# A change to a kernel

A Trainium2 kernel in raw Bass. Each change is traced through the code before it is run; then its result is given, and at the end why.

## The inputs

From the reference program:

~~~python
D_MODEL = 1024
BATCH = 1
SEQ = 256
DEPTH = 2
MEM_LEN = 256
HG_HEADS = 8
HG_KDIM = 128
HG_VDIM = 128
HG_QK_W = HG_HEADS * HG_KDIM
HG_WIDTH = HG_HEADS * HG_VDIM
HG_CHUNK = 64
MLA_HEADS = 8
MLA_NOPE = 64
MLA_ROPE = 32
MLA_VDIM = 64
MLA_WIDTH = MLA_HEADS * MLA_VDIM
MLA_Q_RANK = 256
MLA_KV_RANK = 128
ROPE_THETA = 10000.0
Q_BLOCK = 128
MEM_HEADS = 4
MEM_HDIM = 128
MEM_WIDTH = MEM_HEADS * MEM_HDIM
MIX_WIDTH = HG_WIDTH + MLA_WIDTH + MEM_WIDTH
IN_SIZES = (HG_QK_W, HG_QK_W, HG_WIDTH, HG_WIDTH,
            MLA_Q_RANK, MLA_KV_RANK, MLA_ROPE, MLA_WIDTH,
            MEM_WIDTH, MEM_WIDTH)
IN_WIDTH = sum(IN_SIZES)
IN_OFFSETS = tuple(int(v) for v in np.cumsum(IN_SIZES)[:-1])
DEEPNORM_ALPHA = (2 * DEPTH) ** 0.25
DEEPNORM_BETA = (8 * DEPTH) ** -0.25
RMS_EPS = 1e-6
LN_EPS = 1e-5
NEG_BIG = -1e30
DEPTH_2 = 1
MIX_WIDTH_2 = D_MODEL
ATTN_WIDTH = MIX_WIDTH_2 // 2
POOL_WIDTH = MIX_WIDTH_2 - ATTN_WIDTH
N_HEADS = 8
HEAD_DIM = ATTN_WIDTH // N_HEADS
def setup_inputs(seed=0):
    out = dict(first_inputs(seed))
    for name, value in second_inputs(seed + 1).items():
        if name != "x":
            out[name + "_2"] = value
    return out
def setup_inputs(seed=0):
    import zlib
    import numpy as np
    out = dict(_drawn_inputs(seed))
    spreads = {}
    factors = {'mem': 5.214,
     'hgrn_lb_logits': 3.47,
     'hgrn_out_norm': 7.725,
     'mla_q_norm': 8.0,
     'mla_kv_norm': 8.0,
     'w_mla_uq': 3.646,
     'w_mla_uk': 4.003,
     'w_mla_uv': 2.78,
     'w_mem_k': 5.885,
     'w_mem_v': 5.088,
     'b_ada_2': 4.083,
     'norm1_g_2': 3.833,
     'norm2_g_2': 2.785}
    for name, (base, spread) in spreads.items():
        noise = np.random.default_rng([zlib.crc32(name.encode()), seed]).standard_normal(out[name].shape)
        drawn = base * np.exp(spread * noise) if base else spread * noise
        out[name] = __import__('jax').numpy.asarray(drawn.astype(out[name].dtype))
    for name, factor in factors.items():
        out[name] = (out[name] * factor).astype(out[name].dtype)
    return out
~~~

## The kernel

This version passes the check below. Parts that the changes do not touch are left out, as marked.

~~~python
import numpy as np
P = 128
D_MODEL = 1024
T = 256
TT = T // P
DC = D_MODEL // P
DEPTH = 2
HG_HEADS = 8
GH = HG_HEADS // 2
MLA_HEADS, NOPE, ROPE, MLA_V = 8, 64, 32, 64
Q_RANK = 256
MEM_HEADS = 4
# ... lines 13 to 17 left out
COLS = 512
RING = 3
# ... lines 20 to 26 left out
EARLY_SLOT, EARLY_UNTIL = N_SLOTS, 24
N_DIAG = 8
N_SPLIT = 2
IN_UNITS = [("G0", 3072), ("G1", 3584), ("GM", 4512), ("GE", 5536), ("F0", 1024), ("F1", 1536),
            ("Q0", 0), ("Q1", 512), ("C", 4096), ("I0", 2048), ("I1", 2560), ("MQ", 5024)]
B2 = DEPTH
N_MOD = 6
# ... lines 34 to 45 stand in the diff
            W22 E3t K0au W23 W24 W25 K0bu K1bu W26 EU0 W27 W28 W29 W30 W31 Hu K20 W32 K21 W33 W35 W36 W37 W41 K22 W42
# ... lines 47 to 53 stand in the diff
    E1t W9 OMu W10 W12 K1bt W13 W14 W15 W16 T2 W17 W18 Zu W19 W20 E2t W22 E3t W24 W25 K0bu W26 W27 W28 W29 W30 W31
# ... lines 55 to 62 stand in the diff
    D54 D55 Rt4 D56 Rt5 XP4 D57 D60 D61 D68 Rt6 GT4 D69 D70 D72 D73 Rt7 D74 D75 D76 D78 D79 D80 XP5 GT5 D81 D83 D85
    Ru0 D88 Ru1 D92 Ru2 D96 Ru3 D100 XP6 D108 GT6 D110 Ru4 D114 Ru5 D118 Ru6 D122 Ru7 D126 XP7 D136 GT7 D140 FS0
    D156 FN0 D256 FS1 FN1"""
def pe_tasks():
    out, loads, pieces = [], 0, 0
    for text in PE_ORDER:
        tasks = []
        for task in text.split():
            if task == "LD":
                task, loads = f"LD{loads}", loads + 1
            if task == "AD":
                task, pieces = f"AD{pieces}", pieces + 1
# ... lines 75 to 79 left out
ONE_SLOT = {"MK", "MV", "F0", "F1", "Q0", "Q1", "G0", "G1", "GM", "GE", "I0", "I1", "MQ",
            "BQ", "BK", "BV", "BU", "K0", "K1", "K2", "K3"}
PARTS = "abctuvw"
def unit_of(task):
    if task in ("J3", "J1"):
        return {"J3": "I1", "J1": "I0"}[task]
    known = task[:2] in ONE_SLOT or output_unit(task[:2])
    return task[:2] if known else "UP" if task == "UQ" else None
# ... lines 88 to 91 left out
OUT_UNITS = [list(dict.fromkeys(task[:2] for task in tasks if output_unit(task[:2]))) for tasks in TASKS]
def stream():
    out, loads = [], []
    for l, tasks in enumerate(TASKS):
        for task in tasks:
            name = task[0] if task[0] == "C" else unit_of(task)
            if task[:2] == "LD":
# ... lines 99 to 103 left out
STREAM, LOADS = stream()
UNIT = {key: n for n, key in enumerate(STREAM)}
def level_blocks(m):
    half = 2 ** (m - 1)
# ... lines 108 to 110 left out
def big_uses():
    out, uses, turn = {}, [0, 0], 0
    for l, name in STREAM:
        if name == OUT_UNITS[l][0]:
            out[l, "OUT"] = tuple(uses)
            uses = [uses[0] + 1, uses[1] + 1]
            turn = 0
# ... lines 118 to 124 stand in the diff
            if name in ("K1", "K2", "K3"):
                turn = 1
            out[l, name] = (turn, uses[turn])
            uses[turn] += 1
            turn = 1 - turn
    return out
BIG = big_uses()
# ... lines 132 to 134 left out
UP_W = UQ_W + 2 * 512
# ... lines 136 to 138 left out
def bank_uses(l, task):
# ... lines 140 to 147 left out
    if l == B2 and task[0] == "Y":
        return [("AO", (1, 5).index(int(task[1:])))] if task in ("Y1", "Y5") else []
    if task[:2] == "AD" or task in ("VEC", "SK", "N", "KR"):
        return [(task,)]
    if task == "UQ":
        return [(task, j) for j in range(4)]
    if task == "UK":
        return [(task, j) for j in range(2)]
    if task == "UV":
        return [("UV", t) for t in range(TT)]
# ... lines 158 to 165 left out
EXPERT_PARTS = [(0, 0, 1), (0, 1, 2), (0, 2, 4), (0, 4, 6), (0, 6, 8), (1, 0, 4), (1, 4, 8)]
def part_starts():
    return {tile * PICKS + first * TOPK: n + 1 for n, (tile, first, last) in enumerate(EXPERT_PARTS)}
BANK_FIXED = {("PT", 3): 3, ("AO", 1): 2, ("PT", 4): 3, ("PT", 5): 3}
def bank_index():
    out, n, uses, turn = {}, 0, [0, 0, 0, 0], 0
# ... lines 172 to 174 left out
    for l in range(DEPTH + 1):
        few = False
        for task in TASKS[l]:
            few = few or (l == B2 and task == "Zt")
            if l == B2 and task == "Y2":
                use((l, ("AO", 1)), BANK_FIXED["AO", 1])
            for key in bank_uses(l, task):
# ... lines 182 to 187 left out
                elif few:
                    use((l, key), turn % 2)
                    turn += 1
# ... lines 191 to 243 left out
def build(nc, d, out):
# ... lines 245 to 253 left out
    with ExitStack() as ctx:
        def sb(name, shape, dt=f32):
            return ctx.enter_context(nc.sbuf_tensor(name, shape, dt))
# ... lines 257 to 259 left out
        home = sb("home", [P, DC * COLS])
# ... lines 261 to 266 left out
        modc = sb("modc", [P, N_MOD, DC])
# ... lines 268 to 273 left out
        xT = sb("xT", [P, DC, T])
        memT = sb("memT", [P, DC, T])
        ring = sb("ring", [P, RING, DC * COLS])
# ... lines 277 to 282 left out
        hv = sb("hv", [P, TT, D_MODEL])
# ... lines 284 to 352 left out
        pj = [ctx.enter_context(nc.psum_tensor(f"pj{i}", [P, 1024], f32)) for i in range(2)]
# ... lines 354 to 356 left out
        def sem(name):
            if name not in made:
                made[name] = ctx.enter_context(nc.semaphore(name))
            return made[name]
# ... lines 361 to 366 left out
        def after(eng, name, l, i=0):
            eng.wait_ge(sem(name), l * PER[name] + i + 1)
        GATE_OF = {name: n for n, name in enumerate(t for t in ACT_ORDER.split() if t in ("G0", "G1", "GM", "GE"))}
        def bank_of(key):
            return bank[BANK[key][1]]
        def mod_key(j):
            return next((l, (f"AD{j}",)) for l in range(DEPTH) if (l, (f"AD{j}",)) in BANK)
# ... lines 374 to 389 left out
        def value_blocks(l):
            return [ring[:, UNIT[l, name] % RING, :].rearrange("p (c n) -> p c n", c=DC)[:, half:half + DC // 2, :]
                    for half in (0, DC // 2) for name in ("I0", "I1")]
        def x_blocks():
            return [xT[:, half:half + DC // 2, t * P:(t + 1) * P] for t in range(TT) for half in (0, DC // 2)]
        def ring_loads(n):
            return 16 * (n // RING + 1)
        def unit_done(eng, l, name):
            eng.wait_ge(sem("unit_done"), UNIT[l, name] + 1)
# ... lines 399 to 412 left out
        def _(sp):
            def load(dst, src, name="consts_load"):
                sp.dma_start(dst, src).then_inc(sem(name), 16)
            MEM_HALF = DC // 2 * T
# ... lines 417 to 420 left out
            def weights(n):
# ... lines 422 to 435 left out
                if n >= RING:
                    sp.wait_ge(sem("unit_done"), n - RING + 1)
                slot, first, width = n % RING, 0, UP_W if STREAM[n][1] == "UP" else DC * COLS
                if n == 0:
                    first = width // 2
# ... lines 441 to 444 left out
                load(ring[:, slot, first:width], d["units"][n, :, first:width], f"ring_load{slot}")
# ... lines 446 to 464 left out
            for l in range(DEPTH + 1):
                units = [name for k, name in LOADS if k == l]
                for name in units:
                    if name[:2] == "LD":
# ... lines 469 to 483 left out
                    if name == units[3] and l == B2:
# ... lines 485 to 487 left out
                        for row, c in ((row_gate1, 2), (row_gate2, 5)):
                            load(row, mod_rows[c * DC:(c + 1) * DC, :].rearrange("(o c) p -> o (c p)", o=1)
# ... lines 490 to 508 left out
        def _(pool):
            g = nc.gpsimd
            do = steps(pool, "pool_step")
            def sums_of_blocks(l):
                x11, x12, x21, x22 = x_blocks()
                s1, s2, s3, s4 = [sums_of_x[:, k, :, :] for k in range(4)]
                if l:
                    after(pool, "xT_ready", l - 1, 3)
                    unit_done(pool, l - 1, "I0")
                else:
                    pool.wait_ge(sem("xT_load"), 16)
                do(g.tensor_tensor(s1, x21, x22, ALU.add))
# ... lines 521 to 540 stand in the diff
                if piece == 2:
                    sums_of_blocks(l)
                if piece == 4:
                    sums_of_values(l, False)
                if piece == 5:
                    sums_of_values(l, True)
                pool.wait_ge(sem("mod_load"), 16 * (j + 1))
# ... lines 548 to 551 left out
                for c in range(1, DC):
                    do(g.tensor_scalar(mod_w[:, c, :], mod_w[:, c, :], silu_c[:, c:c + 1], None, ALU.mult))
                    do(g.tensor_tensor(part, part, mod_w[:, c, :], ALU.add), "mod_partial" if c == DC - 1 else None)
# ... lines 555 to 564 left out
            do(g.tensor_tensor(mixed, mixed, uT, ALU.subtract), "pool_mixed")
# ... lines 566 to 568 left out
            for n in range(ROWS):
# ... lines 570 to 575 left out
                elif k in (0, 1):
                    unit_done(pool, B2, "K1")
                elif k in (2, 3):
                    pool.wait_ge(sem("y2_ready"), 2)
                elif k in (4, 5):
                    unit_done(pool, B2, OUT_UNITS[B2][-1])
# ... lines 582 to 585 left out
                elif k > 6:
                    unit_done(pool, B2, ("O1", "O1", "K2", "K2", "K0", "K0", "K3", "E7", "K3", "K3")[k - 7])
# ... lines 588 to 605 left out
        def _(pe):
            def last(ins, name="bank_filled"):
                ins.then_inc(sem(name), 1)
            def transposes(key, pairs):
                bank_empty(pe, key)
                for dst, src in pairs:
                    ins = nc.tensor.transpose(dst, src, eye[:, :])
# ... lines 613 to 617 left out
            def channel_major(l, name, act, width=COLS, part="", some=None):
# ... lines 619 to 622 left out
                s, use = BIG[l, name]
                first = P if part == "u" else 0
# ... lines 625 to 630 left out
                for m in columns:
                    n = min(P, width - m)
                    if n == 32:
                        for c in range(DC):
                            k = 32 * (c % 4)
                            ins = nc.tensor.matmul(pj[s][k:k + 32, 2 * m:2 * m + T], ring[:, slot, c * COLS + m:c * COLS + m + 32],
# ... lines 637 to 640 left out
                    chunks = range(DC)
                    if split and m == COLS - P:
                        chunks = chunks[DC // 2:] if part == "c" else chunks[:DC // 2]
                    for c in chunks:
                        at = m * DC + c * P if UNIT[l, name] == 0 else c * COLS + m
                        if UNIT[l, name] == 0 and m == 0 and c % (DC // 2) == 0:
                            pe.wait_ge(sem(f"mem_load{2 * c // DC}"), 16)
                            pe.wait_ge(sem(f"first_load{2 * c // DC}"), 16)
                        ins = nc.tensor.matmul(pj[s][0:n, 2 * m + first:2 * m + stop], ring[:, slot, at:at + n],
                                               act[:, c, first:stop], start=(c == 0), stop=(c == DC - 1))
                if part in ("", "c", "u") or (part == "b" and not split):
                    last(ins, "unit_done")
                return ins
            def token_major(l, name, act, part=""):
                slot = loaded(l, name)
                w = ring[:, slot, :].rearrange("p (c n) -> p c n", c=DC)
                s, use = BIG[l, name]
                if use and part != "b":
                    pe.wait_ge(sem(f"pj_free{s}"), use)
                for t in {"": range(TT), "a": (0,), "b": (1,)}[part]:
                    for c in range(DC):
                        ins = nc.tensor.matmul(pj[s][:, t * COLS:(t + 1) * COLS], act[:, c, t * P:(t + 1) * P],
                                               w[:, c, :], start=(c == 0), stop=(c == DC - 1))
                if part in ("", "b"):
                    last(ins, "unit_done")
            pe.wait_ge(sem("ones_ready"), 1)
            for k in range(WARM):
                nc.tensor.matmul(pj[1][:, 0:P], ones_mean[:, :], ones_mean[:, :], start=True, stop=True)
            def output_product(l, name, tiles=range(TT), halves=range(2)):
                j = int(name[1:])
                first, stop = name == OUT_UNITS[l][0], name == OUT_UNITS[l][-1]
                if first:
                    for s in tiles:
                        pe.wait_ge(sem(f"pj_free{s}"), BIG[l, "OUT"][s])
                slot = loaded(l, name)
                w = ring[:, slot, :].rearrange("p (c n) -> p c n", c=4)
                for t in tiles:
                    for n in halves:
                        for c in range(4):
                            ins = nc.tensor.matmul(
                                pj[t][:, n * 512:(n + 1) * 512], yT[:, 4 * j + c, t * P:(t + 1) * P],
                                w[:, c, n * 512:(n + 1) * 512],
                                start=(first and c == 0), stop=(stop and c == 3))
# ... lines 684 to 687 left out
                if t == TT - 1 and halves[-1] == 1:
                    last(ins, "unit_done")
# ... lines 690 to 750 left out
                    h, s = (own[n // 2], n % 2) if t else (own[n], 0)
                    c = h // 2 - own[0] // 2
                    ins = nc.tensor.matmul(bank_of(key)[64 * (h % 2):64 * (h % 2) + 64, c * P:(c + 1) * P],
                                           vM[:, s, h * 64:(h + 1) * 64], pT_of[i % 2][:, n * P:(n + 1) * P],
                                           start=(s == 0), stop=(s == t))
                last(ins)
            def values_product(l, task):
# ... lines 758 to 773 stand in the diff
                    pe.wait_ge(sem("j_copied1"), l + 1)
                elif k == 7:
                    pe.wait_ge(sem("j_weights3"), l + 1)
                    pe.wait_ge(sem("j_seen2"), l + 1)
                elif k == 4:
                    pe.wait_ge(sem("j_weights4"), l + 1)
                    pe.wait_ge(sem("j_seen6"), l + 1)
                rows, w, dst = {3: (s4, w22, a1), 1: (x11, w11, a0), 5: (s1, w12, b0), 2: (x12, w21, b1),
                                6: (s2, w22, a0), 7: (s3, w11, b1), 4: (x22, w21, a0)}[k]
                for c in range(DC // 2):
                    ins = nc.tensor.matmul(dst, rows[:, c, :], w[:, c, :], start=(c == 0), stop=(c == DC // 2 - 1))
                if k in (6, 4):
                    last(ins, "unit_done")
                elif k != 5:
                    last(ins, f"j_product{k}")
            def level(l, g, m):
                after(pe, "lvl_ready", l, 8 * g + m - 1)
                Q = big[:, m % 3, :].rearrange("p (h t) -> p h t", t=T)
                K = big[:, 0, :].rearrange("p (h t) -> p h t", t=T) if m == 1 else Q
                for j in range(2 if m < 8 else 1):
                    key = (l, ("L", g, m, j))
                    bank_empty(pe, key)
# ... lines 796 to 806 left out
            def readout(l, n):
# ... lines 808 to 813 left out
                for k in range(2):
                    hd = 2 * i + k
                    c = (GH * g + hd) * P
                    v = [hv[:, t, c:c + P] for t in range(TT)]
# ... lines 818 to 837 left out
            for l in range(DEPTH):
                for task in TASKS[l]:
# ... lines 840 to 843 left out
                    elif task[0] == "C":
# ... lines 845 to 848 left out
                        channel_major(l, "C", xT, 416, task[1:])
                    elif name in ("G0", "G1", "GM", "GE", "F0", "F1", "Q0", "Q1", "MQ"):
                        channel_major(l, name, xT, COLS, part)
                    elif task[0] == "J":
# ... lines 853 to 855 left out
                    elif task == "VEC":
                        pe.wait_ge(sem("eye_load"), 16)
                        pe.wait_ge(sem("consts_load"), 16 * N_CONST)
                        transposes((0, ("VEC",)), [(bank_of((0, ("VEC",)))[:, 0:P], vec_rows)])
                        pe.wait_ge(sem("ones_ready"), 1)
                    elif name == "MV":
# ... lines 862 to 864 left out
                    elif name == "AD":
# ... lines 866 to 876 left out
                    elif task == "N":
                        key = (l, ("N",))
# ... lines 879 to 884 left out
                    elif task == "KR":
                        key = (l, ("KR",))
# ... lines 887 to 892 left out
                    elif task == "UQ":
                        w_uq, w_uk, w_uv = up_weights(loaded(l, "UP"))
                        after(pe, "c_normed", l)
                        for j in range(4):
                            key = (l, ("UQ", j))
# ... lines 898 to 904 left out
                    elif task == "UK":
                        w_uq, w_uk, w_uv = up_weights(loaded(l, "UP"))
                        for j in range(2):
                            key = (l, ("UK", j))
# ... lines 909 to 914 left out
                    elif task == "UV":
                        w_uq, w_uk, w_uv = up_weights(loaded(l, "UP"))
                        for t in range(TT):
                            key = (l, ("UV", t))
# ... lines 919 to 922 left out
                        pe.sem_inc(sem("unit_done"), 1)
# ... lines 924 to 933 left out
            def expert_queries(name, columns, tiles):
                if name in ("K1", "K2", "K3"):
# ... lines 936 to 938 left out
                    w = [rows.rearrange("p (c n) -> p c n", c=DC // 2)[:, c, :] for rows in homes for c in range(DC // 2)]
# ... lines 940 to 943 left out
                first, stop = tiles[0] * P, tiles[-1] * P + P
# ... lines 945 to 1100 left out
        def _(act):
# ... lines 1102 to 1105 left out
            def small_tables():
# ... lines 1107 to 1112 left out
                do(a.activation(silu_c, vec[:, V_C:V_C + DC], ACT.Silu), "silu_c")
                log_exp_tables()
            def freed(l, name):
                s, use = BIG[l, name]
                return f"pj_free{s}", use + 1
            def transposed_x(l, task, chunks=range(4), scale=None, shift=None):
                for j in chunks:
# ... lines 1120 to 1122 left out
                    dst = xT[:, c0:c0 + 4, t * P:(t + 1) * P]
                    src = bank_of(key)[:, :].rearrange("p (c n) -> p c n", c=4)
                    if scale is None:
                        do(a.copy(dst, src), *bank_free(key))
                    else:
                        for c in range(4):
                            do(a.activation(dst[:, c, :], src[:, c, :], ACT.Identity, scale=scale[:, c0 + c:c0 + c + 1],
                                            bias=shift[:, c0 + c:c0 + c + 1]), *(bank_free(key) if c == 3 else ()))
                    act.sem_inc(sem("xT_ready"), 1)
# ... lines 1132 to 1140 left out
            def weights_transposed(l, i):
                key = (l, ("PT", i))
                bank_filled(act, key)
                do(a.copy(pT[:, i % 2, :, :].rearrange("p a t -> p (a t)"), bank_of(key)[:, :]), *bank_free(key))
                act.sem_inc(sem("pt_ready"), 1)
            def row_norm(src, t, e, scale, sums, done, shift=0.0, spare=sm[:, :, :, :].rearrange("p a b t -> p (a b t)")):
# ... lines 1147 to 1149 left out
                do(a.activation(stat[:, 12 + t:13 + t], stat[:, 12 + t:13 + t], ACT.Exp, scale=-0.5), done)
            for l in range(DEPTH):
                for task in (ACT_HEAD[l] + " " + ACT_ORDER).split():
                    if (l, task) in BIG and task != "OUT":
                        s, _ = BIG[l, task]
                    if task == "X":
                        transposed_x(l, "X", (2, 3))
                    elif task == "VEC":
                        if l == 0:
                            small_tables()
                    elif task in ("G0", "G1", "GM", "GE"):
                        g = ("G0", "G1", "GM", "GE").index(task)
                        if l and GATE_OF[task] == 0:
                            unit_done(act, l - 1, OUT_UNITS[l - 1][-1])
                        unit_done(act, l, task)
                        do(a.activation(yT[:, 4 * g:4 * g + 4, :].rearrange("p a t -> p (a t)"), pj[s][:, :], ACT.Silu),
                           *freed(l, task))
                        act.sem_inc(sem("gates"), 1)
# ... lines 1168 to 1180 left out
                    elif task in ("Q0", "Q1"):
                        q = int(task[1])
                        unit_done(act, l, task)
                        do(a.copy(qT[:, 4 * q:4 * q + 4, :].rearrange("p a t -> p (a t)"), pj[s][:, :]), *freed(l, task))
                        act.sem_inc(sem("q_ready"), 1)
                    elif task == "C":
                        unit_done(act, l, task)
                        do(a.copy(flat(cT), pj[s][:, :]), *freed(l, task))
                        act.sem_inc(sem("c_ready"), 1)
# ... lines 1190 to 1197 left out
                    elif task == "N":
                        key = (l, ("N",))
# ... lines 1200 to 1204 left out
                    elif task == "KR":
# ... lines 1206 to 1209 left out
                    elif task == "UQ":
                        for j in range(4):
                            key = (l, ("UQ", j))
                            bank_filled(act, key)
                            do(a.copy(qM[:, 2 * j:2 * j + 2, :].rearrange("p a t -> p (a t)"), bank_of(key)[:, :]),
                               *bank_free(key))
                            act.sem_inc(sem("uq_ready"), 1)
                    elif task == "UK":
                        for j in range(2):
                            key = (l, ("UK", j))
                            bank_filled(act, key)
                            for k in range(2):
                                do(a.copy(kM[0:64, 4 * j + k:4 * j + k + 3:2, :],
                                          bank_of(key)[64 * k:64 * k + 64, :].rearrange("p (h t) -> p h t", t=T)),
                                   *(bank_free(key) if k else ()))
                                act.sem_inc(sem("uk_ready"), 1)
                    elif task == "UV":
                        for t in range(TT):
                            key = (l, ("UV", t))
                            bank_filled(act, key)
                            do(a.copy(vM[:, t, :], bank_of(key)[:, :]), *bank_free(key))
# ... lines 1231 to 1237 stand in the diff
                        do(a.copy(dst[:, :, :].rearrange("p a t -> p (a t)"), pj[s][:, :]), *freed(l, task))
                        act.sem_inc(sem(done), 1)
                    elif task[0] == "S":
                        exps(l, int(task[1:]))
                    elif task[0] == "P":
                        weights_transposed(l, int(task[1:]))
                    elif task[:2] == "HN":
# ... lines 1245 to 1269 left out
            def top_exp(part):
                t, first, last = EXPERT_PARTS[part - 1]
                act.wait_ge(sem("top_centred"), part)
                do(a.activation(top_val[:, t, first:last], top_val[:, t, first:last], ACT.Exp), "top_exp")
# ... lines 1274 to 1278 left out
            def expert_weights(first, last):
                n0 = first
                while n0 < last:
                    t, j = n0 // PICKS, n0 % PICKS
                    size = min(1 if n0 >= ROWS - 4 else 2 if n0 < 16 or n0 >= ROWS - 16 else 4, last - n0, TOPK - j % TOPK)
                    part = next(p for p, (u, a0, a1) in enumerate(EXPERT_PARTS) if u == t and a0 <= j // TOPK < a1)
# ... lines 1285 to 1314 left out
            for task in ACT_LAST.split():
# ... lines 1316 to 1320 left out
                elif name in ("Ht", "Hu"):
                    t = "tu".index(task[1])
                    for j in range(2):
                        key = (l, ("H", 2 * t + j))
                        bank_filled(act, key)
                        do(a.copy(normed[:, t, j * COLS:(j + 1) * COLS], bank_of(key)[:, :]), *bank_free(key))
                        act.sem_inc(sem("h2_ready"), 1)
                elif task == "MT":
                    key = (l, ("MT",))
                    bank_filled(act, key)
                    do(a.copy(mod_turned, bank_of(key)[0:N_MOD * DC, 0:P]), *bank_free(key))
                    act.sem_inc(sem("mod_turned"), 1)
                elif task in ("BU", "BK", "BV"):
                    s, _ = BIG[l, task]
                    unit_done(act, l, task)
                    dst = {"BK": k2, "BV": v2[:, :, :], "BU": uT}[task].rearrange("p a t -> p (a t)")
                    do(a.copy(dst, pj[s][:, :]), *freed(l, task))
                    act.sem_inc(sem({"BK": "k2_ready", "BV": "v2_ready", "BU": "uT_ready"}[task]), 1)
                elif name == "BQ":
                    s, _ = BIG[l, "BQ"]
                    half = "ab".index(task[2])
                    if half:
                        unit_done(act, l, "BQ")
# ... lines 1344 to 1346 left out
                    do(a.mul(q2.rearrange("p a t -> p (a t)")[:, c], pj[s][:, c], HD2 ** -0.5),
                       *(freed(l, "BQ") if half else ()))
                    act.sem_inc(sem("q2_ready"), 1)
                elif task == "SK":
                    key = (l, ("SK",))
                    bank_filled(act, key)
                    do(a.copy(flat(sq)[:, 512:768], bank_of(key)[:, 0:2 * P]), *bank_free(key))
                    act.sem_inc(sem("skT_ready"), 1)
# ... lines 1355 to 1362 left out
                elif task[0] == "P":
# ... lines 1364 to 1366 left out
                    do(a.copy(turned_rows[i if i < 2 else 2 + i % 2], bank_of(key)[:, :]), *bank_free(key))
                    act.sem_inc(sem("turned2"), 1)
# ... lines 1369 to 1372 left out
                elif task in ("K0at", "K0bt", "K1bt"):
                    s, _ = BIG[l, name]
                    act.wait_ge(sem("queries_split"), SPLIT_OF[task] + 1)
                    j, m = 4 * int(task[1]), slice(0, 4) if task[1] == "1" else slice(0, 2) if task[2] == "a" else slice(2, 4)
                    do(a.copy(yT[:, j + m.start:j + m.stop, 0:P], rows(pj[s], m, (0,))))
                    act.sem_inc(sem("peer_q"), 1)
                elif task in ("K0bu", "K1bu"):
                    s, _ = BIG[l, name]
                    unit_done(act, l, name)
                    j = 4 * int(task[1])
                    do(a.copy(yT[:, j:j + 4, P:T], rows(pj[s], slice(0, 4), (1,))), *freed(l, name))
                    act.sem_inc(sem("peer_q"), 1)
                elif task[0] == "K":
                    s, _ = BIG[l, name]
                    unit_done(act, l, name)
                    j = 4 * (int(task[1]) % 2)
                    do(a.copy(yT[:, j:j + 4, :].rearrange("p a t -> p (a t)"), pj[s][:, :]), *freed(l, name))
                    act.sem_inc(sem("peer_q"), 1)
                elif task[0] == "E":
# ... lines 1392 to 1403 left out
                    else:
                        i = int(task[1])
                        do(a.copy(first_scores[i], bank_of(key)[:, 0:T]))
                        do(a.copy(later_scores[:, i, :], bank_of(key)[:, T:2 * T]), *bank_free(key))
                    act.sem_inc(sem("sub_scores"), 1)
# ... lines 1409 to 1417 left out
        def _(dve):
# ... lines 1419 to 1425 left out
            bank_filled(dve, (0, ("VEC",)))
            do(v.tensor_copy(vec[:, :], bank_of((0, ("VEC",)))[:, 0:104]), *bank_free((0, ("VEC",))))
            dve.sem_inc(sem("vec_ready"), 1)
# ... lines 1429 to 1435 left out
            do(v.tensor_scalar(turns, turns, MAGIC, None, ALU.subtract))
# ... lines 1437 to 1450 left out
            do(v.tensor_tensor(lbt[:, 1, :], l0, lbt[:, 0, :], ALU.subtract))
            do(v.tensor_tensor(lbt[:, 2, :], l1, lbt[:, 0, :], ALU.subtract), "lb_centred")
# ... lines 1453 to 1456 left out
            do(v.tensor_tensor(lower[:, 0, 0, :], lbt[:, 1, :], lbt[:, 1, :], ALU.subtract))
            do(v.tensor_tensor(lower[:, 1, 0, :], lbt[:, 1, :], lbt[:, 2, :], ALU.add))
            do(v.tensor_tensor(lower[:, 1, 0, :], lower[:, 1, 0, :], lbt[:, 1, :], ALU.subtract))
# ... lines 1460 to 1469 left out
            def refine_row(t, sums, mean, e, done):
# ... lines 1471 to 1473 left out
                dve.wait_ge(sem(done[0]), done[1])
# ... lines 1475 to 1481 left out
            def level_views(g, m):
# ... lines 1483 to 1491 left out
                b0, b1 = split(wide(b[:, s, :]))
                w0, w1 = split(big[:, m % 3, :])
                return (b0, b1, w0, w1, split(wide(kT[:, s, :]))[0], split(wide(qT[:, s, :]))[1],
                        b0[:, :, n - 1:n].to_broadcast([P, GH * T // (2 * n), n]))
# ... lines 1496 to 1503 left out
            def scale_gain(c, gain, done=None):
                do(v.scalar_tensor_tensor(out=modc[:, c, :], in0=modc[:, c, :], scalar=1.0,
                                          in1=vec[:, gain:gain + DC], op0=ALU.add, op1=ALU.mult), done)
# ... lines 1507 to 1510 left out
            def scaled_rows(task, t, scale, shift):
# ... lines 1512 to 1517 left out
                dve.sem_inc(sem("xT_ready"), 1)
# ... lines 1519 to 1526 left out
            for l in range(DEPTH):
                for task in DVE_ORDER.split():
                    if task in ("F0", "F1"):
                        q = int(task[1])
                        s, use = BIG[l, task]
                        unit_done(dve, l, task)
                        do(v.tensor_scalar(wide(b[:, GH * q:GH * (q + 1), :]), pj[s][:, :], -44.0, None, ALU.max),
                           f"pj_free{s}", use + 1)
                        dve.sem_inc(sem("fz"), 1)
                    elif task == "AD":
                        modulation(pieces)
                        pieces += 1
                    elif task[:2] == "FP":
# ... lines 1540 to 1547 left out
                        do(v.tensor_tensor(big[:, 2, :], big[:, 1, :], big[:, 2, :], ALU.subtract))
                        sums = wide(b[:, s, :])
                        for n in range(GH * TT):
                            seg = big[:, 2, n * P:(n + 1) * P]
                            do(v.tensor_tensor_scan(sums[:, n * P:(n + 1) * P], seg, seg, 0.0, ALU.add, ALU.bypass))
                    elif task[0] == "J":
                        c11, c12, c21, c22 = [hv[:, t, half * COLS:(half + 1) * COLS] for t in range(TT) for half in range(2)]
# ... lines 1555 to 1573 stand in the diff
                        if m >= 3:
                            bank_filled(dve, (l, ("L", g, max(m - 3, 1), 1)))
                        b0, b1, w0, w1, _, _, mid = level_views(g, m)
                        do(v.tensor_tensor(big[:, 0, 1:GH * T:2] if m == 1 else w0, mid, b1 if m == 1 else b0, ALU.subtract))
                        if m == 8:
                            do(v.tensor_copy(w1, b1), "lvl_sub")
                        else:
                            do(v.tensor_tensor(w1, b1, mid, ALU.subtract), "lvl_sub")
# ... lines 1582 to 1596 left out
                    elif task[0] == "L" and task[1:].isdigit():
# ... lines 1598 to 1600 left out
                        for j in range(2 if m < 8 else 1):
# ... lines 1602 to 1604 left out
                            dst = tri[:, 2 * j:2 * j + 2, 0:3:2, :]
                            square = [P, 2, TT, P]
                            if m < 8:
                                mask = level_mask[:, m - 1, :].unsqueeze(1).unsqueeze(1).to_broadcast(square)
                                do(v.copy_predicated(dst, mask, B), *bank_free(key))
# ... lines 1610 to 1612 left out
                        dve.sem_inc(sem("blended"), 1)
                    elif task == "N":
                        after(dve, "c_rstd", l)
                        B = bank_of((l, ("N",)))
                        refine(rstd[:, 0, :], B[:, 0:T], RMS_EPS, sm[:, 0, 0, :], P / Q_RANK)
                        refine(rstd[:, 1, :], B[:, T:2 * T], RMS_EPS, sm[:, 0, 0, :], 1.0, bank_free((l, ("N",))))
# ... lines 1619 to 1623 left out
                    elif task == "KR":
                        key = (l, ("KR",))
# ... lines 1626 to 1658 left out
                    elif task[0] == "Y":
# ... lines 1660 to 1662 left out
                        if i in (0, N_MLA):
                            after(dve, "gates", l, GATE_OF["GE" if i else "GM"])
# ... lines 1665 to 1672 left out
                        dve.sem_inc(sem("y_att"), 1)
# ... lines 1674 to 1689 left out
                    elif task == "LN":
# ... lines 1691 to 1693 left out
                        for t in range(TT):
# ... lines 1695 to 1699 left out
                            for half in range(2):
                                c = slice(half * COLS, (half + 1) * COLS)
                                if t and half:
                                    unit_done(dve, l, OUT_UNITS[l][-1])
                                else:
                                    after(dve, "out_part", l, 2 * t + half)
                                do(v.scalar_tensor_tensor(out=x[:, t, c], in0=x[:, t, c], scalar=ALPHA, in1=pj[t][:, c],
                                                          op0=ALU.mult, op1=ALU.add, accum_out=sums[:, half:half + 1]),
                                   *((f"pj_free{t}", BIG[l, "OUT"][t] + 1) if half else ()))
# ... lines 1709 to 1813 left out
            def centre(part):
                t, first, last = EXPERT_PARTS[part - 1]
# ... lines 1816 to 1819 left out
            def gates_of(part):
                t, first, last = EXPERT_PARTS[part - 1]
# ... lines 1822 to 1858 left out
            for task in DVE_LAST.split():
# ... lines 1860 to 1883 left out
                elif name == "PL":
# ... lines 1885 to 1892 left out
                    dve.sem_inc(sem("pool_out"), 1)
                elif task in ("Y1", "Y5"):
# ... lines 1895 to 1899 left out
                    dve.sem_inc(sem("y2_ready"), 1)
# ... lines 1901 to 1990 left out
~~~

## The check

Each version is built for the chip and then run in the instruction-level simulator with its race detector on. The run must end, and the outputs must be finite and agree with the reference within bounds. A version can fail by a data race, a semaphore race, a deadlock, NaN or inf, wrong values, a read of memory that it has not written, or a refusal by the build. The simulator fills memory that was never written with NaN and refuses most reads of bytes that still belong to an earlier tile.

## Change 1, to the kernel above

~~~diff
--- before.py
+++ after.py
@@ -34,12 +34,10 @@
 MOD_COLS = 256
 N_MOD_PIECES = N_MOD * D_MODEL // MOD_COLS
 PE_ORDER = ["""MKa MKb C VEC F0 N Q0 LD UQ KR F1a UK LD UV S0 F1b L01 S1 L02 AD S2 GMa P0 AD GMb Y0 L03 Q1a L04 Q1b S3
-            P1 L05 Y1 LD AD J3 J1 P2 LD L06 LD S4 S5 P3 J5 J2 Y2 AD Y3 AD P4 J6 J7 Y4 L07 P5 J4 G0a L08 LD Y5 LD AD G0b MQ LD
-            AD HO0 S6 HO1 HN0 L11 GEa AD P6 S7 GEb S8 HN1 L12 LD MV Y6 L13 P7 P8 S9 L14 Y7 G1a G1b P9 Y8 AD L15 LD L16
+            P1 L05 Y1 LD AD J3 J1 P2 LD L06 LD S4 S5 P3 J5 J2 Y2 AD Y3 P4 J6 J7 Y4 L07 P5 J4 G0a L08 Y5 AD G0b MQ LD LD AD HO0 S6 HO1 HN0 L11 GEa LD AD P6 S7 GEb S8 HN1 L12 MV LD AD Y6 L13 P7 P8 S9 L14 Y7 G1a G1b P9 Y8 AD L15 LD L16
             O0t L17 Y9 O0u LD L18 O2t HO2 HO3 AD HN2 AD O2u LD HN3 O3t AD O1t O3u O1u""",
             """MKa Xt MKb Xu MKc C F0 N Q0 LD UQ KR F1a UK LD UV S0 F1b L01 S1 L02 AD S2 GMa P0 AD GMb Y0 L03 Q1a L04 Q1b S3
-            P1 L05 Y1 LD AD J3 J1 P2 LD L06 LD S4 S5 P3 J5 J2 Y2 AD Y3 AD P4 J6 J7 Y4 L07 P5 J4 G0a L08 LD Y5 LD AD G0b MQ LD
-            AD HO0 S6 HO1 HN0 L11 GEa AD P6 S7 GEb S8 HN1 L12 LD MV Y6 L13 P7 P8 S9 L14 Y7 G1a G1b P9 Y8 AD L15 LD L16
+            P1 L05 Y1 LD AD J3 J1 P2 LD L06 LD S4 S5 P3 J5 J2 Y2 AD Y3 P4 J6 J7 Y4 L07 P5 J4 G0a L08 Y5 AD G0b MQ LD LD AD HO0 S6 HO1 HN0 L11 GEa LD AD P6 S7 GEb S8 HN1 L12 MV LD AD Y6 L13 P7 P8 S9 L14 Y7 G1a G1b P9 Y8 AD L15 LD L16
             O0t L17 Y9 O0u LD L18 O2t HO2 HO3 AD HN2 AD O2u LD HN3 O3t AD O1t O3u O1u""",
             """Xt BUt BKt Xu MT BUu BKu BQa BQb SK S0 S1 BVa S2 PL0 PL1 BVb P0 P1 S3 S4 Y0 S5 Y1 O1t P2 O0t P3 O1v Zt Y2 P4
             K0at Y3 E0t P5 Y4 Y5 Ht O1w O0v O0w K0bt W1 W2 E1t W3 W5 W6 W8 K1at K1bt W11 W14 W16 Zu W18 E2t W19 K1au W20
@@ -47,7 +45,7 @@
             W44 W45 K23 EU1 W46 W47 W48 W49 E4 E5 W50 K30 W51 W53 K31 W55 W56 K32 K33 W58 E6 W60 W65 W66 W67 W68 W69 E7
             W256"""]
 ACT_HEAD = ["MK", "X MK"]
-ACT_ORDER = """C VEC N FP0 Q0 UQ KR UK UV Le01 S0 Le02 S1 Le03 P0 GM S2 Le04 Le05 P1 S3 Q1 Le06 JA P2 P3 S4 Le07 S5 P4
+ACT_ORDER = """C VEC N FP0 Q0 UQ KR UK UV Le01 S0 Le02 S1 Le03 P0 GM S2 Le04 Le05 P1 S3 Le06 JA P2 Q1 P3 S4 Le07 S5 P4
     Le08 P5 FP1 G0 Le11 Le12 MQ HO0 S6 HN0 HO1 Le13 S7 P6 Le14 S8 GE HN1 MV P7 P8 Le15 S9 Le16 P9 Le17 G1
     Le18 HO2 HN2 HO3 HN3 LN"""
 ACT_LAST = """Xu BU BK BQa BQb SK S0 S1 MT S2 BV P0 P1 S3 S4 P2 S5 OMta OMtb P3 Zt K0at P4 P5 E0t Ht T1 W3 K0bt W5 W6 W7 W8
@@ -55,8 +53,8 @@
     EU0 T3 K1bu W32 W33 W35 Hu W38 W39 W40 W41 W43 W44 W47 W48 W49 EU1 W50 W51 K23 E4 W52 E5 W53 W54 W56 W57 K33 W58
     W59 W60 T4 W61 W63 W64 E6 W65 W69 W70 W71 E7 W73 W78 W79 T5 W102 T6 W130 T7 W148 FN0 W256 FN1"""
 DVE_ORDER = """F0 N FP0 R0 R1 R2 R3 Da01 KR Da02 S0 Db01 P0 Db02 L01 S1 Da03 L02 AD Db03 Da04 F1 AD S2 Da05 L03 Da06
-    Db04 Y0 L04 P1 Db05 Da07 S3 Db06 Y1 AD L05 P2 P3 L06 S4 P4 S5 JC Y2 AD P5 Db07 Y3 Da08 AD JU JV Y4 Db08 L07 JW Y5 L08
-    FP1 Da11 Da12 AD Db11 AD HO0 S6 L11 P6 HO1 HN0 Da13 Db12 Db13 S7 AD Da14 S8 P7 P8 HN1 Db14 L12 Y6 L13
+    Db04 Y0 L04 P1 Db05 Da07 S3 Db06 Y1 AD L05 P2 P3 L06 S4 P4 S5 JC Y2 AD P5 Db07 Y3 Da08 JU JV Y4 Db08 L07 JW Y5 L08
+    FP1 Da11 Da12 AD Db11 AD HO0 S6 L11 P6 HO1 HN0 Da13 Db12 Db13 S7 AD Da14 S8 P7 P8 HN1 Db14 L12 AD Y6 L13
     Da15 Da16 S9 Da17 P9 Y7 Db15 Db16 L14 Y8 AD L15 L16 Db17 L17 Da18 Db18 L18 Y9 HO2 AD HO3 HN2 AD HN3 AD LN"""
 DVE_LAST = """Xu S0 S1 S2 PL0 PL1 N0 N1 S3 N2 S4 S5 N3 N4 Y1 N5 OMt NMt Zt Ra Y5 Rt0 XP1 GT1 D1 D3 D6 OMu D7 D8 D9 Rt1 D10 D11
     D12 XP2 D14 D16 NMu D17 GT2 D19 D20 Zu D21 D23 Rt2 D24 D25 Rt3 D27 XP3 D28 D31 D34 D36 GT3 D37 D45 D47 D51 D53
@@ -118,7 +116,7 @@
         elif name == "I1":
             out[l, "J"] = tuple(uses)
             uses = [uses[0] + 1, uses[1] + 1]
-            turn = 1
+            turn = 0
         elif name == "I0":
             pass
         elif name in ONE_SLOT or name == "C":
@@ -521,20 +519,24 @@
                 do(g.tensor_tensor(s2, s1, x11, ALU.subtract))
                 do(g.tensor_tensor(s3, x11, x21, ALU.subtract))
                 do(g.tensor_tensor(s4, x12, s2, ALU.subtract), "x_sums")
+            def in_chunks(dst, first, second, done):
+                for c in range(DC // 2):
+                    do(g.tensor_tensor(dst[:, c, :], first[:, c, :], second[:, c, :], ALU.subtract),
+                       done if c == DC // 2 - 1 else None)
             def sums_of_values(l, last):
                 w11, w12, w21, w22 = value_blocks(l)
                 if last:
                     pool.wait_ge(sem("j_product2"), l + 1)
-                    do(g.tensor_tensor(w21, w21, w22, ALU.subtract), "j_weights4")
+                    in_chunks(w21, w21, w22, "j_weights4")
                     return
                 for name in ("I1", "I0"):
                     n = UNIT[l, name]
                     pool.wait_ge(sem(f"ring_load{n % RING}"), ring_loads(n))
-                do(g.tensor_tensor(w12, w12, w11, ALU.subtract), "j_weights1")
+                in_chunks(w12, w12, w11, "j_weights1")
                 pool.wait_ge(sem("j_product3"), l + 1)
-                do(g.tensor_tensor(w22, w22, w12, ALU.subtract), "j_weights2")
+                in_chunks(w22, w22, w12, "j_weights2")
                 pool.wait_ge(sem("j_product1"), l + 1)
-                do(g.tensor_tensor(w11, w22, w11, ALU.subtract), "j_weights3")
+                in_chunks(w11, w22, w11, "j_weights3")
             pool.wait_ge(sem("silu_c"), 1)
             for j in range(N_MOD_PIECES):
                 l, piece = j // (N_MOD_PIECES // DEPTH), j % (N_MOD_PIECES // DEPTH)
@@ -758,16 +760,16 @@
                 x11, x12, x21, x22 = x_blocks()
                 w11, w12, w21, w22 = value_blocks(l)
                 s1, s2, s3, s4 = [sums_of_x[:, k, :, :] for k in range(4)]
-                a0, a1, b0, b1 = [pj[s][:, half * COLS:(half + 1) * COLS] for s in range(2) for half in range(2)]
+                a0, a1, b0, b1 = [pj[s][:, half * COLS:(half + 1) * COLS] for s in (1, 0) for half in range(2)]
                 k = int(task[1])
                 if k == 3:
                     loaded(l, "I1")
-                    pe.wait_ge(sem("pj_free0"), BIG[l, "J"][0])
+                    pe.wait_ge(sem("pj_free1"), BIG[l, "J"][1])
                     pe.wait_ge(sem("x_sums"), l + 1)
                 elif k == 1:
                     loaded(l, "I0")
                 elif k == 5:
-                    pe.wait_ge(sem("pj_free1"), BIG[l, "J"][1])
+                    pe.wait_ge(sem("pj_free0"), BIG[l, "J"][0])
                     pe.wait_ge(sem("j_weights1"), l + 1)
                 elif k == 6:
                     pe.wait_ge(sem("j_weights2"), l + 1)
@@ -1231,7 +1233,7 @@
                             act.sem_inc(sem("uv_ready"), 1)
                     elif task == "JA":
                         act.wait_ge(sem("j_product1"), l + 1)
-                        do(a.copy(hv[:, 1, COLS:], pj[0][:, 0:COLS]), "j_copied1")
+                        do(a.copy(hv[:, 1, COLS:], pj[1][:, 0:COLS]), "j_copied1")
                     elif task in ("MQ", "MK", "MV"):
                         unit_done(act, l, task)
                         dst, done = {"MQ": (qE, "qE_ready"), "MK": (kE, "kE_ready"), "MV": (vE, "vE_ready")}[task]
@@ -1555,19 +1557,19 @@
                         if task == "JC":
                             dve.wait_ge(sem("j_copied1"), l + 1)
                             dve.wait_ge(sem("j_product2"), l + 1)
-                            do(v.tensor_tensor(c11, c22, pj[1][:, COLS:], ALU.add), "j_seen2")
+                            do(v.tensor_tensor(c11, c22, pj[0][:, COLS:], ALU.add), "j_seen2")
                         elif task == "JU":
                             unit_done(dve, l, "I1")
-                            do(v.tensor_tensor(c21, c22, pj[0][:, 0:COLS], ALU.add), "j_seen6")
-                            do(v.tensor_tensor(c12, c21, pj[1][:, 0:COLS], ALU.add))
+                            do(v.tensor_tensor(c21, c22, pj[1][:, 0:COLS], ALU.add), "j_seen6")
+                            do(v.tensor_tensor(c12, c21, pj[0][:, 0:COLS], ALU.add))
                         elif task == "JV":
                             dve.wait_ge(sem("j_product7"), l + 1)
-                            do(v.tensor_tensor(c22, c12, pj[1][:, COLS:], ALU.add))
-                            do(v.tensor_tensor(c21, c21, pj[1][:, COLS:], ALU.add), "pj_free1", BIG[l, "J"][1] + 1)
-                            do(v.tensor_tensor(c12, c12, pj[0][:, COLS:], ALU.add))
+                            do(v.tensor_tensor(c22, c12, pj[0][:, COLS:], ALU.add))
+                            do(v.tensor_tensor(c21, c21, pj[0][:, COLS:], ALU.add), "pj_free0", BIG[l, "J"][0] + 1)
+                            do(v.tensor_tensor(c12, c12, pj[1][:, COLS:], ALU.add))
                         else:
                             unit_done(dve, l, "I0")
-                            do(v.tensor_tensor(c21, c21, pj[0][:, 0:COLS], ALU.add), "pj_free0", BIG[l, "J"][0] + 1)
+                            do(v.tensor_tensor(c21, c21, pj[1][:, 0:COLS], ALU.add), "pj_free1", BIG[l, "J"][1] + 1)
                             dve.sem_inc(sem("hv_ready"), 2)
                     elif task[:2] == "Da":
                         g, m = int(task[2]), int(task[3])
~~~

### Trace

1. Hunks, in order.
 - `PE_ORDER`, both layers: `LD`/`AD` positions move, touching SP load order, the small PSUM banks, `mod_load` and `mod_partial`.
 - `ACT_ORDER`: `Q1` moves from before `Le06` to after `P2`; touches `pj0`, `qT`.
 - `DVE_ORDER`: the `AD` after `Da08` goes, one appears after `L12`.
 - `big_uses`: `turn` after `I1` becomes 0, touching pj owners and `pj_free` counts.
 - Pool: `in_chunks` splits three-dimensional subtractions into four, on ring slots.
 - `values_product`, `JA`, `JC`, `JU`, `JV`, final J branch: `pj[0]` and `pj[1]` swap.

2. Counts of `LD` and `AD`. In layer 0 the new `LD`s stand after Q0, UK, Y1, P2, L06, MQ (two), GEa, MV, L15, O0u and O2u: 12. `AD`s follow L02, P0, Y1, Y2, Y5, MQ, GEa, MV, Y8, HO3, HN2 and O3t: 12. `N_MOD_PIECES` is 6·1024/256 = 24, so 12 per layer. `DVE_ORDER` has `AD` after L02, F1, Y1, Y2, Da12, Db11, S7, L12, Y8, HO2, HN2, HN3: also 12. No piece is lost.

3. Unit order in layer 0, by first task: MK0 C1 F0=2 Q0=3 UP4 F1=5 GM6 Q1=7 I1=8 I0=9 G0=10 MQ11 GE12 MV13 G1=14. The SP stretch becomes I0, LD3, LD4, G0, MQ, LD5, LD6, GE, LD7, MV, LD8, G1. Can it lock? A unit waits `unit_done >= n - RING + 1`: G0 needs 8 (Q1), MQ needs 9 (J6), GE needs 10 (J4), MV needs 11 (G0). J6 needs `j_weights2`, which Pool makes at the head of piece 4, before that piece's `mod_load` wait. J4 needs `j_weights4`, made at the head of piece 5; that follows partial 4, whose load LD4 precedes G0 in the SP stream. No unit load waits on its own product.

4. The guard between an `LD` and the reuse of `mod_w`, and Pool's wait for its partial buffer, are in left-out lines. Taking the tightest form, with LDj behind partial j-1 and partial j behind PE's AD(j-1): LD5 waits partial 4, which waits AD3 after Y2, ahead of J6. LD6 waits partial 5, which waits AD4 after Y5; PE needs only G0 for that, and G0 is loaded earlier. LD7 waits AD5, after MQ, already loaded. LD8 waits AD6, after GEa, already loaded. LD9 waits AD7, after MV. Even that form has no cycle.

5. Small banks. Four banks besides the pj pair are suggested by `[0, 0, 0, 0]`; the assignment rule is left out, so take rotation by four as a test. New PE uses: Y3=1, P4=2, Y4=3, L07=4,5, P5=6, L08=7, Y5=8, AD4=9, AD5=10, HO0=11, S6=12, HO1=13, HN0=14, L11=15,16, AD6=17. HO1 needs AD4 drained; DVE runs it before HO0. HN0 needs AD5, also before HO0 on DVE. L11 needs HO0 and S6, both earlier on DVE. Later: S8, HN1, L12 (two), AD7, Y6, L13; AD7 waits S8, Y6 waits HN1, L13 waits L12, and DVE reads `HN1 Db14 L12 AD Y6 L13`. The removed DVE `AD` left PE in the same stretch, so no DVE wait lacks its fill. This closes under rotation; another rule cannot be tested.

6. `big_uses` in layer 0. Units alternate MK 0, C 1, F0 0, Q0 1, F1 0, GM 1, Q1 0. At J, `uses` is [4, 3], so `BIG[l, "J"] = (4, 3)`. J3 waits `pj_free1` for 3 (MK's partner chain C, Q0, GM), and J5 waits `pj_free0` for 4 (MK, F0, F1, Q1). Then turn 0 gives G0 pj0, MQ pj1, GE pj0, MV pj1, G1 pj0. `OUT` then holds (8, 6) and resets turn to 0, so layer 1 starts alike.

7. Does moving `Q1` on ACT lock J5? ACT now runs `Le06 JA P2 Q1 P3`. JA waits `j_product1`; J1 is behind J3, which needs GM drained, and ACT did GM long before. ACT's P2 needs PE's P2, which stands before J5. Q1 then raises `pj_free0` to 4. PE's P3 and S5 do not need ACT beyond earlier fills in the printed lines, and Q1 awaits only `unit_done`. J3 and J1 write only pj1, so Q1's late read of pj0 meets no J write.

8. J operands by hand. `for s in (1, 0)` makes a0 = pj1[0:512], a1 = pj1[512:], b0 = pj0[0:512], b1 = pj0[512:]. `JA` reads a0 from `pj[1][:, 0:COLS]`. `JC` reads b1 from `pj[0][:, COLS:]`. `JU` adds a0 from pj1, then b0 from pj0. `JV` adds b1 twice from pj0, then a1 from pj1. The final branch adds a0 from pj1. All seven sources moved together and the values are unchanged.

9. Bank conflicts and early frees. Each half is 512 fp32, one 2 KiB bank, which the Trainium skill's PSUM page gives as the unit that two engines must not touch together in a quadrant. J6 rewrites a0 after `j_copied1`; J7 rewrites b1 after `j_seen2`; J4 rewrites a0 after `j_seen6`. JV may read a1 while J4 writes a0: different banks. `pj_free0` rises on JV's second op, the last pj0 reader; JU's b0 read is earlier on DVE. Only then does G0 write pj0. JV's a1 read is before `pj_free1`, which rises in the last branch, so MQ cannot overwrite it.

10. One wait changes its owner later: `O0t` uses pj0, where G1 now sits instead of MV. PE has `G1a G1b P9 Y8 AD L15 LD L16 O0t L17`, and ACT has `Le16 P9 Le17 G1 Le18`. Can `Le17` need a task behind O0t? It follows `Da17`, which by `max(m - 3, 1)` needs the fill of L14, before G1a on PE. On DVE, Da17 stands before P9. PE's P9 also precedes O0t. ACT therefore reaches G1 and increments `pj_free0` to 8, the value O0t awaits. PE may idle there, but it proceeds; the u outputs on pj1 now wait for MV, which ACT drained earlier.

11. Pool chunks. `value_blocks` gives [P, 4, 512]; `DC // 2` is 4, so c = 0..3 covers each block. Each `g.tensor_tensor` takes SBUF [P, 512] operands in identical positions, so in-place subtraction stays elementwise, with no cross-partition read. Is PE released when only the fourth chunk has landed? The GPSIMD page of the Trainium skill warns that consecutive Pool instructions do not synchronise the cores. The body of `steps(pool, "pool_step")` is left out; its name, and `part` being accumulated in place through the same `do`, indicate a chain of completed steps, in which the fourth completion follows the first three. The previous order of `j_product3`, `j_product1` and `j_product2` waits is kept, so no chunk overwrites rows still being read by PE.

12. Semaphore order. J contributes exactly one increment to each `pj_free`: pj0 goes Q1, JV, G0; pj1 goes GM, last J branch, MQ. PE's waits separate each adjacent pair, so no other increment satisfies a wait early.

13. Weighing: no fault follows from the printed lines. The riskiest new access is G0's write into pj0 after JV, closed by `"pj_free0", BIG[l, "J"][0] + 1` on the last pj0 read; next is O0t behind G1, closed by ACT reaching G1 without O0t. Residual doubt lies in the hidden bank rule, `mod_w` guard and `steps`. The forecast is a pass.

Verdict before the run: it passes the check (chance of passing: 85 in 100).

### Result

The version failed with a data race.

~~~text
RaceCondition: Single-core race (core 0)
WRITE(ring) without proper synchronization with prior op READ(ring) which is Pool instruction #78, but this WRITE is only synchronized with Pool instructions through #77. The current op is SDMA packets on HWDGE queue of SP (qSPDynamicHW) engines 0,1,2,3,4,5,6,7,8,9,10,11,12,13,14,15 (#38 on engine 0).
Prior Instruction I-403 :  PL TensorTensor wait:S[j_product1]>=1 out=[dt.float32@ring_set:[[12288, 128], [1, 512]]] in=[dt.float32@ring_set+10240:[[12288, 128], [1, 512]], dt.float32@ring_set:[[12288, 128], [1, 512]]] op=AluOpType.subtract  update:S[pool_step]++1
Current Instruction I-104 :  SP DMACopy wait:S[unit_done]>=9 out=[dt.float32@ring_set+8192:[[12288, 128], [1, 4096]]] in=[dt.float32@in_units_set+5767168:[[4096, 128], [1, 4096]]] queue=qSPDynamicHW mode=Copy oob_is_err=True cce_op=AluOpType.bypass single_packet=False ant_dge_precooked=True  update:S[ring_load2]+=16
~~~

## Trying a fix

SP's current write targets slot 2 from element 8192 and waits `unit_done` >= 9, so it loads unit 11, `MQ`, over unit 8, `I1`. Pool's prior #78 reads `w22` at 10240 and `w11` at 0: the first `j_weights3` chunk. J6 makes count nine, yet of Pool's weight sums waits only for `j_weights2`, hence #77. The later `j_weights4` subtraction reads `w22` too. Formerly LD5 and LD6 stood before `MQ`; their left-out guards likely ordered SP behind partials 4 and 5, hence behind both readers. The changed `PE_ORDER` rows, in both layers, put them after `MQ`. A repair must order the load overwriting `I1` after `j_weights4`. Moving `unit_done` to J7 would cover only `j_weights3`; a wait in `weights` covers both and keeps the order. `I0` needs nothing: J4 waits for `j_weights4`.

~~~diff
--- before.py
+++ after.py
@@ -434,4 +434,6 @@
                 if n >= RING:
                     sp.wait_ge(sem("unit_done"), n - RING + 1)
+                    if STREAM[n - RING][1] == "I1":
+                        sp.wait_ge(sem("j_weights4"), STREAM[n - RING][0] + 1)
                 slot, first, width = n % RING, 0, UP_W if STREAM[n][1] == "UP" else DC * COLS
                 if n == 0:
~~~

The added wait puts `MQ` behind every Pool read of `I1`, in both layers. Deadlock is the new risk: `j_weights4` stands before piece 5's `mod_load` wait and needs J2 and piece 4, whose LD4 precedes G0 and `MQ` on SP. Pool raises the semaphore once per layer, in order, so the count fits `l + 1`. What remains is another ordering that the moved LDs used to supply in left-out lines, or a hidden numerical or bank fault. Chance of passing: 84 in 100.

The patched version passed the check.

The pass confirms that the load order which the check refused is now accepted and that the added wait locks neither layer; it isolates no hunk of the change, and the patched version was not run on a chip. What LD5 and LD6 formerly waited for stays a guess at left-out lines. The patch cures the fault. It gives up loading `MQ`, and SP's later work, between J6 and `j_weights4`.

## Why change 1 failed

The deciding rule, from the code, is that the waits in front of a load must cover, directly or through other engines, every earlier read and write of its ring slot, while `unit_done` counts only PE's use of I1. Before the change LD6 likely shielded w22 by accident, through Pool's order. The race would exist on a chip too: the Trainium skill's overview calls unsynchronised access to the same memory a real hazard, and MQ's weights could enter w11 or w21.

The trace in hindsight. Step 3 stopped short, though its sentences hold. It wrote "MQ needs 9 (J6)" and "J6 needs `j_weights2`", but asked only "Can it lock?" and closed with "No unit load waits on its own product." It never asked whether I1's slot is dead once PE has finished J6.

Step 4 tested the moved loads only for cycles. It never asked what LD5 and LD6, formerly ahead of MQ on SP, had held back. Step 11 checked Pool's writes against PE's reads but not MQ's load against Pool's reads. Splitting into chunks did not create the hazard: the whole-block subtractions read w22 at the same points, and the patched version passed with the chunks in place.

Step 13's "no fault follows from the printed lines" therefore fails. The counts in steps 2 and 6, the half-by-half swap in step 8 (eight pj reads, of the seven products) and the `pj_free` order in step 12 hold on recount.

To carry over. When a load order moves, list for each reused ring slot every reader and writer on every engine and check that each is ordered before the load, by the load's own waits or by earlier ones on the issuing engine, directly or through another engine. Ask also which accidental waits the moved loads used to place in front of it on the same queue.
